# A change to a kernel

A Trainium2 kernel in Tile. Each change is traced through the code before it is run; then its result is given, and at the end why.

## The inputs

From the reference program:

~~~python
D_MODEL = 2048
BATCH = 1
SEQ = 512
DEPTH = 1
DEC_BATCH = 8
DEC_SEQ = 16
PAST_LEN = 512
CHUNK = 64
Q_BLOCK = 128
A_HEADS = 8
A_DK = 64
A_DV = 2 * A_DK
A_WIDTH = A_HEADS * A_DV
B_HEAD = 64
B_WIDTH = D_MODEL - A_WIDTH
B_HEADS = B_WIDTH // B_HEAD
W_RANK = 64
A_RANK = 64
G_RANK = 128
RW_COLS = 3 * B_WIDTH + W_RANK + A_RANK + G_RANK
RW_SPLITS = [B_WIDTH, 2 * B_WIDTH, 3 * B_WIDTH, 3 * B_WIDTH + W_RANK, 3 * B_WIDTH + W_RANK + A_RANK]
IN_COLS = 3 * A_WIDTH + RW_COLS
D_FF = 5632
FFN_CONV = 3
EPS = 1e-6
GN_EPS = 64e-5
kernel_name = 'hymba_diffattn_rwkv7_convffn_stream'
_first_inputs = setup_inputs
_narrow_inputs = setup_inputs
~~~

The reference program's inputs, by name, type and shape:

~~~text
x_prompt: float32 [1, 512, 2048]
x_sample: float32 [8, 16, 2048]
c_prompt: float32 [1, 2048]
c_sample: float32 [8, 2048]
cache_k: float32 [1, 8, 512, 8, 128]
cache_v: float32 [1, 8, 512, 8, 128]
state_wkv: float32 [1, 8, 16, 64, 64]
state_shift: float32 [1, 8, 3328]
state_ffn_conv: float32 [1, 8, 2, 11264]
w_ada: float32 [1, 2048, 12288]
b_ada: float32 [1, 12288]
g_pre_mix: float32 [1, 2048]
g_post_mix: float32 [1, 2048]
g_pre_ffn: float32 [1, 2048]
g_post_ffn: float32 [1, 2048]
w_in: float32 [1, 2048, 6400]
lam_q1: float32 [1, 64]
lam_k1: float32 [1, 64]
lam_q2: float32 [1, 64]
lam_k2: float32 [1, 64]
g_subln: float32 [1, 128]
mu_shift: float32 [1, 3328]
w0: float32 [1, 1024]
w_w2: float32 [1, 64, 1024]
a0: float32 [1, 1024]
w_a2: float32 [1, 64, 1024]
w_g2: float32 [1, 128, 1024]
k_k: float32 [1, 1024]
k_a: float32 [1, 1024]
r_k: float32 [1, 16, 64]
ln_x_w: float32 [1, 1024]
ln_x_b: float32 [1, 1024]
w_out: float32 [1, 2048, 2048]
w_up: float32 [1, 2048, 11264]
w_conv_ffn: float32 [1, 3, 11264]
w_down: float32 [1, 5632, 2048]
~~~

## The kernel

This version passes the check below. Parts that the changes do not touch are left out, as marked.

~~~python
import math
from contextlib import ExitStack
import concourse.bass as bass
import concourse.tile as tile
from concourse import mybir
from concourse._compat import with_exitstack
F32 = mybir.dt.float32
F16 = mybir.dt.float16
I32 = mybir.dt.int32
AF = mybir.ActivationFunctionType
ALU = mybir.AluOpType
AX = mybir.AxisListType
P = 128
D = 2048
KD = 16
TP = 512
NS = 8
TS = 16
T = TP + NS * TS
HN = ((0, 384), (384, 640))
HF = ((320, 640), (0, 320))
DFF = 5632
NPAIR = DFF // P
SECS = (6, 6, 6, 2, 6, 6, 6, 6)
HT = T // 2
NPE = 6
WS = 3
WF = 4
WH = 5
RING = 5
NE = 2
EPS = 1e-6
GN_EPS = 64e-5
SW = 64.0
SH = 16.0
INV = 1.0 / (SW * SH)
LAM_INIT = 0.8 - 0.6 * math.exp(-0.3 * 0)
C_DEC = math.exp(-0.5)
V_BADA = 0
V_GPM = 96
V_GPO = 112
V_GPF = 128
V_GPOF = 144
V_MU = 160
V_W0 = 186
V_A0 = 194
V_KK = 202
V_KA = 210
V_RK = 218
V_LNW = 226
V_LNB = 234
V_GSUB = 242
NV = V_GSUB + 1
C_BONE = 0
C_CEN = 128
C_MP = 256
C_MS = 320
C_SM = 384
C_DP = 386
C_DS = 450
C_SEL = 530
C_NEG = 539
C_LM = 795
C_E16 = 797
NC = 813
C_ID = NC
# ... lines 67 to 96 left out
class Interleave:
    SLACK = 0.4
    class Task:
        def __init__(self, gen, prio, t):
            self.gen, self.prio, self.t, self.want, self.held, self.send = gen, prio, t, None, [], None
    def __init__(self):
        self.on = False
        self.clk = 0.0
        self.eng = {"A": 0.0, "V": 0.0}
        self.cur = None
        self.tasks = []
        self.mk = None
        self.busy_pump = False
    def start(self, banks):
        self.on = True
        self.free_at = {b: 0.0 for b in banks}
        self.pinned = set()
    def off(self):
        self.on = False
    def pe(self, cost):
        self.clk += cost
        if self.cur:
            self.cur.t = self.clk + 0.2
    def op(self, e, cost):
        s = max(self.eng[e], self.cur.t if self.cur else self.clk)
        self.eng[e] = s + cost
        if self.cur:
            self.cur.t = self.eng[e] + 0.12
    def wait(self, us):
        if self.cur:
            self.cur.t = max(self.cur.t, self.clk) + us
    def spawn(self, gen, prio, t=None):
        if t is None:
            t = self.cur.t if self.cur else self.clk
        self.tasks.append(self.Task(gen, prio, t))
        self.tasks.sort(key=lambda z: z.prio)
    def take(self):
        b = min((b for b in self.free_at if b not in self.pinned), key=lambda b: self.free_at[b])
        self.pinned.add(b)
        return b
    def unpin(self, b):
        self.pinned.discard(b)
        self.free_at[b] = self.cur.t if self.cur else self.clk
    def ready(self, z, now):
        w = z.want
        if callable(w):
            return w()
        if z.t + self.SLACK > now:
            return False
        n = w[1] if isinstance(w, tuple) else (w or 0)
        return n <= sum(1 for b, t in self.free_at.items() if b not in self.pinned and t + self.SLACK <= now)
# ... lines 148 to 159 left out
        prev, self.cur = self.cur, z
# ... lines 161 to 168 left out
        self.cur = prev
    def pump(self):
        if not self.on or self.cur:
            return
        go = True
        while go:
            go = False
            for z in list(self.tasks):
                if self.ready(z, self.clk):
                    self.resume(z)
                    go = True
                    break
    def step(self):
        assert self.tasks
        self.pump()
        self.clk += 0.1
    def drain(self, cond):
        while not cond():
            self.step()
@with_exitstack
def layer_kernel(ctx: ExitStack, tc: tile.TileContext, xT, cT, vecs, consts, lamv, wada1, wada2,
# ... lines 190 to 193 left out
    def nm(s):
        uid[0] += 1
        return f"{s}_{uid[0]}"
    S = Interleave()
    MUL, ADD, SUB = ALU.mult, ALU.add, ALU.subtract
    def free(o):
        n = 1
        for d in o.shape[1:]:
            n *= d
        return n
    def mm(out, lhsT, rhs, start, stop):
        nc.tensor.matmul(out, lhsT, rhs, start=start, stop=stop, skip_group_check=True)
        n = free(out)
        if rhs.dtype == F16:
            S.pe(n / 2400 + 0.002)
        else:
            m = out.shape[0]
            S.pe(max(64, n) * 4 / 2400 / (4 if m <= 32 else 2 if m <= 64 else 1) + 0.005)
    def act(out, in_, func, scale=1.0, bias=0.0, accum=None):
        if accum is None:
            nc.scalar.activation(out, in_, func, scale=scale, bias=bias)
        else:
            nc.scalar.activation(out, in_, func, scale=scale, bias=bias, accum_out=accum)
        S.op("A", free(out) * 0.833e-3 + 0.22)
    def tt(out, a, b, op):
        nc.vector.tensor_tensor(out, a, b, op)
        S.op("V", free(out) * 1.04e-3 + 0.07)
    def ts(out, a, s1, s2=None, op0=ALU.mult, op1=None):
        if op1 is None:
            nc.vector.tensor_scalar(out, a, s1, None, op0)
        else:
            nc.vector.tensor_scalar(out, a, s1, s2, op0, op1)
        S.op("V", free(out) * 0.55e-3 + 0.07)
    def stt(out, a, s, b, op0, op1):
        nc.vector.scalar_tensor_tensor(out, a, s, b, op0, op1)
        S.op("V", free(out) * 1.04e-3 + 0.07)
    def cpy(out, a, psum=False):
        nc.vector.tensor_copy(out, a)
        S.op("V", free(out) * (1.04e-3 if psum else 0.55e-3) + 0.07)
    def rec(out, a):
        nc.vector.reciprocal(out, a)
        S.op("V", free(out) * 6.5e-3 + 0.07)
    def rmax(out, a):
        nc.vector.reduce_max(out, a, axis=AX.X)
        S.op("V", free(a) * 1.04e-3 + 0.07)
    cp = ctx.enter_context(tc.tile_pool(name="cp", bufs=1))
    dr = ctx.enter_context(tc.tile_pool(name="dr", bufs=1, space=bass.MemoryType.DRAM))
    pp = ctx.enter_context(tc.tile_pool(name="pp", bufs=1, space=bass.MemoryType.PSUM))
    wp = ctx.enter_context(tc.tile_pool(name="wp", bufs=1))
    ap_ = ctx.enter_context(tc.tile_pool(name="ap", bufs=1))
    def bank(i):
        return pp.tile([P, 512], F32, tag=f"b{i}", name=nm("ps"))
    S.mk = bank
    class Rot:
        def __init__(self, ids):
            self.ids, self.i = ids, 0
        def __call__(self):
            b = bank(self.ids[self.i % len(self.ids)])
            self.i += 1
            return b
    ident = cp.tile([P, P], F32, name="ident")
    ones = cp.tile([P, P], F32, name="ones")
    ggm = cp.tile([P, KD, 9], F32, name="ggm")
    gsf = cp.tile([P, KD, 9], F32, name="gsf")
    shf = cp.tile([P, KD, 9], F32, name="shf")
    ggf = cp.tile([P, KD, 9], F32, name="ggf")
    mxd = [dr.tile([P, 2, T], F16, name=f"mxd{i}") for i in range(KD)]
    x1d = dr.tile([P, KD, T], F32, name="x1d")
    def split(hl, st, n):
        act(hl[:, 0, :n], st[:, :n], AF.Copy, scale=SW)
        stt(hl[:, 1, :n], st[:, :n], SW, hl[:, 0, :n], MUL, SUB)
    wpools = [(wp, WS)]
    def unit(src, n):
        st = wp.tile([P, 1024], F32, tag="ws", bufs=WS, name=nm("ws"))
        nc.sync.dma_start(st[:, :n], src)
        hl = wp.tile([P, 2, 1024], F16, tag="wh", bufs=WH, name=nm("wh"))
        split(hl, st, n)
        return hl
    def gstep(ps, it, rhs, n0, n1, first, last):
        hl, kk, k = it
        n = n1 - n0
        wh_, wl_ = hl[:, 0, kk * P:(kk + 1) * P], hl[:, 1, kk * P:(kk + 1) * P]
        rh, rl = rhs(k, 0, n0, n1), rhs(k, 1, n0, n1)
        mm(ps[:, :n], wh_, rh, first, False)
        mm(ps[:, :n], wh_, rl, False, False)
        mm(ps[:, :n], wl_, rh, False, last)
    def gemm(ps, order, rhs, n0, n1):
        for i, it in enumerate(order):
            gstep(ps, it, rhs, n0, n1, i == 0, i == len(order) - 1)
            S.pump()
    def rsqrt(out, src, pool, tag):
        shp = list(src.shape)
        y = pool.tile(shp, F32, tag=tag + "y", name=nm("rsy"))
        t = pool.tile(shp, F32, tag=tag + "t", name=nm("rst"))
        hx = pool.tile(shp, F32, tag=tag + "h", name=nm("rsh"))
        ts(t.bitcast(I32), src.bitcast(I32), 1, None, ALU.arith_shift_right)
        ts(y.bitcast(I32), t.bitcast(I32), -1, 0x5F3759DF, MUL, ADD)
        ts(hx, src, -0.5)
        for it in range(3):
            tt(t, y, y, MUL)
            tt(t, t, hx, MUL)
            stt(out if it == 2 else y, t, 1.5, y, ADD, MUL)
    def split_act(hl, src, n0, n1):
        act(hl[:, 0, n0:n1], src, AF.Copy)
        tt(hl[:, 1, n0:n1], src, hl[:, 0, n0:n1], SUB)
    def sv(ap2):
        return ap2.rearrange("p (s t) -> p s t", t=TS)
    def sb(v):
        return v.unsqueeze(2).broadcast_to([P, NS, TS])
    hT = ap_.tile([P, KD, 2, T], F16, tag="A", name="hT")
    def rh_h(k, part, n0, n1):
        return hT[:, k, part, n0:n1]
    START = (49, 48, 24, 32, 40)
    mix_pool = ctx.enter_context(ExitStack())
    mc = mix_pool.enter_context(tc.tile_pool(name="mc", bufs=1))
    cst = mc.tile([P, NC], F32, name="cst")
    vec = mc.tile([P, NV], F32, name="vec")
    cta = mc.tile([P, KD, 32], F32, name="cta")
    ssh = mc.tile([P, 26, NS], F32, name="ssh")
    sho = mc.tile([P, 26, 9], F32, name="sho")
    w0h = mc.tile([P, 8], F32, name="w0h")
    a0h = mc.tile([P, 8], F32, name="a0h")
    nkk_v = mc.tile([P, 8], F32, name="nkk_v")
    ka2 = mc.tile([P, 8], F32, name="ka2")
    kb2 = mc.tile([P, 8], F32, name="kb2")
    gsub = mc.tile([P, 1], F32, name="gsub")
    lam = mc.tile([P, 1], F32, name="lam")
    dpl = mc.tile([P, 64], F32, name="dpl")
    dsl = mc.tile([P, 80], F32, name="dsl")
    lpa = mix_pool.enter_context(tc.tile_pool(name="lpa", bufs=1))
    def ext_tile():
        return lpa.tile([P, 1 + TP + NS * (TS + 1)], F32, tag="ext", bufs=3, name=nm("ext"))
    def ext_s(e):
        return e[:, 1 + TP:].rearrange("p (s t) -> p s t", t=TS + 1)
    def ext_mix(pool, e, idx, tag):
        es = ext_s(e)
        x = pool.tile([P, T], F32, tag=tag, name=nm(tag))
# ... lines 331 to 342 left out
    with ExitStack() as sx:
        sp = sx.enter_context(tc.tile_pool(name="sp", bufs=1))
        cin = sp.tile([P, KD, 9], F32, name="cin")
        gsm = sp.tile([P, KD, 9], F32, name="gsm")
        shm = sp.tile([P, KD, 9], F32, name="shm")
        lam_in = sp.tile([P, 4, 64], F32, name="lam_in")
        xs = [sp.tile([P, T], F32, name=f"x_{j}") for j in range(KD)]
# ... lines 350 to 359 left out
        cth = sp.tile([P, KD, 9], F32, name="cth")
        act(cth, cin, AF.Tanh, scale=0.5)
        ts(cth, cth, 0.5, 0.5, MUL, ADD)
        tt(cta[:, :, 0:9], cth, cin, MUL)
        acc = sp.tile([P, T], F32, name="sqs")
        for j in range(KD):
            sq = acc if j == 0 else sp.tile([P, T], F32, tag="sq", bufs=3, name=nm("sq"))
# ... lines 367 to 372 left out
        ms = sp.tile([P, 5], F32, name="ms")
        rs = sp.tile([P, 5], F32, name="rs")
        ts(ms, stb[:, 0:5], 1.0 / D, EPS, MUL, ADD)
        rsqrt(rs, ms, sp, "rq")
        rb = sp.tile([P, T], F32, name="rb")
        for n0, n1 in HN:
# ... lines 379 to 382 left out
        b1 = sp.tile([P, KD], F32, name="b1")
        g16 = sp.tile([P, KD], F32, name="g16")
# ... lines 385 to 393 left out
        for j in range(KD):
# ... lines 395 to 398 left out
            for a in range(4):
                w = sp.tile([P, 1024], F32, tag="wa", bufs=8, name=nm("wa"))
# ... lines 401 to 404 left out
            asb = sp.tile([P, 256], F32, tag="asb", bufs=2, name=nm("asb"))
# ... lines 406 to 411 left out
            xn = sp.tile([P, T], F32, tag="xn", bufs=2, name=nm("xn"))
            tt(xn, xs[j], rb, MUL)
            hf = sp.tile([P, T], F32, tag="hf", bufs=2, name=nm("hf"))
# ... lines 415 to 434 left out
        lpr = sp.tile([P, 2, 64], F32, name="lpr")
        lsm = sp.tile([P, 2], F32, name="lsm")
# ... lines 437 to 440 left out
        lco = sp.tile([P, 2], F32, name="lco")
        lam1 = sp.tile([P, 1], F32, name="lam1")
# ... lines 443 to 459 left out
    lp = mix_pool.enter_context(tc.tile_pool(name="lp", bufs=1, reuse_waits="tile"))
# ... lines 461 to 463 left out
    gb = Rot([0, 1])
    fl = set()
    def in_chunk(ci, evac):
        us = [unit(winT[ci, :, u * 1024:(u + 1) * 1024], 1024) for u in range(2)]
        order = [(us[k // 8], k % 8, k) for k in range(KD)]
        for h, (n0, n1) in enumerate(HN):
            ps = gb()
            gemm(ps, order, rh_h, n0, n1)
            evac(h, n0, n1, ps)
    def rw_in(ci):
        e = ext_tile()
        def ev(h, n0, n1, ps):
            if h == 0:
                act(e[:, 1:385], ps[:, 0:384], AF.Copy, scale=INV)
            else:
                act(e[:, 385:513], ps[:, 0:128], AF.Copy, scale=INV)
                act(ext_s(e)[:, :, 1:TS + 1], sv(ps[:, 128:256]), AF.Copy, scale=INV)
        in_chunk(ci, ev)
        return e
    HS = (slice(0, 64), slice(64, 128))
    HB = (slice(0, 32), slice(64, 96))
    HK = (slice(32, 64), slice(96, 128))
    HB16 = (slice(0, 16), slice(64, 80))
    NB = 10
    wrow = lp.tile([P, 20], F32, name="wrow")
    nc.vector.memset(wrow, 1.0)
    zer = lp.tile([P, T], F32, tag="pts", name="zer")
    nc.vector.memset(zer, 0.0)
    tds = [dr.tile([2 * NB, 32, 2, 32], F32, name=f"td{i}") for i in range(2)]
    for z in tds:
        nc.gpsimd.dma_start(z.rearrange("b (q t) u j -> (b q) (t u j)", q=4), zer[0:8 * NB, 0:512])
# ... lines 495 to 497 left out
    def on_halves(pst, fn):
        for (n0, n1), ps in zip(HN, pst):
            fn(ps[:, :n1 - n0], n0, n1)
    class Seg:
        def __init__(self):
            self.AR = lp.tile([P, NB, 64], F32, tag="AR", bufs=2, name=nm("AR"))
            self.GB = lp.tile([P, NB, 128], F32, tag="GB", bufs=2, name=nm("GB"))
            self.VT = lp.tile([P, NB, 64], F32, tag="VT", bufs=2, name=nm("VT"))
    def rwkv(c, er, ek, ev):
# ... lines 507 to 516 left out
        wl = lp.tile([P, 256], F32, tag="lora", bufs=2, name=nm("lora"))
        nc.sync.dma_start(wl, lora[c])
        L0 = lp.tile([P, T], F32, tag="L0", name=nm("L0"))
        L1 = lp.tile([P, T], F32, tag="L1", name=nm("L1"))
        th = lp.tile([P, T], F32, tag="th", name=nm("th"))
        nk = lp.tile([P, T], F32, tag="nk", name=nm("nk"))
        t2 = lp.tile([P, T], F32, tag="t2", name=nm("t2"))
        dcol = lp.tile([P, 24], F32, tag="dcol", bufs=2, name=nm("dcol"))
        bo = lp.tile([P, T], F32, tag="bo", bufs=2, name=nm("bo"))
        S.wait(3.0)
        pst = yield 2
        on_halves(pst, lambda ps, n0, n1: mm(ps, wl[0:64, 0:P], tw[0:64, n0:n1], True, True))
# ... lines 529 to 534 left out
        cur, nxt = L1, L0
# ... lines 536 to 543 left out
        act(Dc, L1, AF.Exp, scale=-0.5 * C_DEC)
        act(Rc, L1, AF.Exp, scale=0.5 * C_DEC)
# ... lines 546 to 548 left out
        sq = lp.tile([P, T], F32, tag="t2", name=nm("sq"))
# ... lines 550 to 557 left out
        act(t2, th, AF.Identity, scale=ka2[:, c:c + 1], bias=kb2[:, c:c + 1])
# ... lines 559 to 564 left out
        def bonus():
            pst = yield 2
            on_halves(pst, lambda ps, n0, n1: mm(ps, cst[:, C_BONE:C_BONE + P], t2[:, n0:n1], True, True))
            on_halves(pst, lambda ps, n0, n1: tt(bo[:, n0:n1], xv[:, n0:n1], ps, MUL))
            fl.add(("bonus", c))
        S.spawn(bonus(), 1)
        S.spawn(chain(c, wl, dcol, bo), 0)
        for s in range(2):
# ... lines 573 to 575 left out
            AR, GB, VT = sg_.AR, sg_.GB, sg_.VT
            BT = lp.tile([P, NB, 64], F32, tag="BT", name=nm("BT"))
# ... lines 578 to 599 left out
            gd = dr.tile([2 * NB, 32, 32], F32, tag="gd", bufs=2, name=nm("gd"))
# ... lines 601 to 632 left out
    def inverse(c, s, gd):
        GB, VT = segs[c, s].GB, segs[c, s].VT
        td = tds[s]
        S.wait(4.0)
        yield 0
        AU = lp.tile([4 * NB, 16, 16], F32, tag="AU", bufs=2, name=nm("AU"))
        TU = lp.tile([4 * NB, 2, 16, 16], F32, tag="TU", bufs=2, name=nm("TU"))
        for d in range(2):
            o = slice(16 * d, 16 * d + 16)
            nc.sync.dma_start(AU[2 * NB * d:2 * NB * d + 2 * NB], gd[:, o, o])
        X = TU[:, 0]
        tuf = TU.rearrange("p u t j -> p (u t j)")
        nc.gpsimd.memset(tuf, 0.0)
        nc.gpsimd.memset(tuf[:, 0:256:17], 1.0)
        S.wait(4.0)
        yield 0
        for k in range(15):
            n, m = 15 - k, k + 1
            tm = lp.tile([4 * NB, 64], F32, tag="fs", bufs=2, name=nm("fs"))
            tv = tm[:, 0:n * m].rearrange("p (t j) -> p t j", j=m)
            tt(tv, X[:, k:k + 1, 0:m].broadcast_to([4 * NB, n, m]),
               AU[:, k, k + 1:16].unsqueeze(2).broadcast_to([4 * NB, n, m]), MUL)
            tt(X[:, k + 1:16, 0:m], X[:, k + 1:16, 0:m], tv, ADD)
        cpy(TU[:, 1], X.rearrange("p t j -> p j t"))
        for d in range(2):
            o = slice(16 * d, 16 * d + 16)
            for u in range(2):
                nc.sync.dma_start(td[:, o, u, o], TU[2 * NB * d:2 * NB * d + 2 * NB, u])
        S.wait(4.0)
        yield 0
        for h in range(2):
            nc.sync.dma_start(VT[HB[h]], td[NB * h:NB * h + NB].rearrange("b t u j -> t b (u j)"))
        S.wait(4.0)
        yield 0
        ps, = yield 1
        UT = lp.tile([P, NB, 16], F32, tag="UT", name=nm("UT"))
        for i in range(NB):
            for h in range(2):
                mm(ps[HB[h], 16 * i:16 * i + 16], GB[HB16[h], i, 0:32], VT[HB16[h], i, 0:16], True, True)
        for h in range(2):
            stt(UT[HB[h]], ps[HB[h], 0:160].rearrange("p (b j) -> p b j", j=16), cst[HB[h], C_LM + 1:C_LM + 2],
                cst[HB[h], C_E16:C_E16 + 16].unsqueeze(1).broadcast_to([32, NB, 16]), MUL, ADD)
        ps, = yield 1
        for i in range(NB):
            for h in range(2):
                mm(ps[HB[h], 16 * i:16 * i + 16], VT[HB[h], i, 32:64], UT[HB[h], i, :], True, True)
        for h in range(2):
            cpy(VT[HB[h], :, 0:16], ps[HB[h], 0:160].rearrange("p (b j) -> p b j", j=16), psum=True)
# ... lines 681 to 690 left out
    def first(sg_, i, pc, rhs_s, w):
        N = 64 * w
        def vrep(h):
            v = sg_.VT[HK[h], i, :]
            return v if w == 1 else v.unsqueeze(1).broadcast_to([32, w, 64])
        for h in range(2):
            mm(pc[HB[h], 0:N], sg_.AR[HS[h], i, 0:32], rhs_s(h), True, False)
        for h in range(2):
            mm(pc[HK[h], 0:N], ident[HK[h], HK[h]], vrep(h), True, True)
        for h in range(2):
            mm(pc[HB[h], 0:N], sg_.GB[HK[h], i, 0:32], vrep(h), False, True)
    def streams(c, ys, dcol):
        sn = lp.tile([P, NS, 64], F32, tag="sn", name=nm("sn"))
# ... lines 704 to 706 left out
        GB, AR = sg_.GB, sg_.AR
        for q in range(4):
# ... lines 709 to 711 left out
            XV = lp.tile([P, 128], F32, tag="XVs", name=nm("XVs"))
# ... lines 713 to 731 left out
    def chain(c, wl, dcol, bo):
# ... lines 733 to 736 left out
        ys = lp.tile([P, T], F32, tag="ys", bufs=2, name=nm("ys"))
        S.spawn(streams(c, ys, dcol), 1)
        St = lp.tile([P, 64], F32, tag="S", bufs=3, name=nm("S"))
# ... lines 740 to 743 left out
        for b in range(16):
# ... lines 745 to 749 left out
            GB, AR = sg_.GB, sg_.AR
            pc, = yield 1
            first(sg_, i, pc, lambda h: St[HS[h], :], 1)
            XV = lp.tile([P, 64], F32, tag="XV", bufs=2, name=nm("XV"))
# ... lines 754 to 757 left out
            S2 = lp.tile([P, 64], F32, tag="S", bufs=3, name=nm("S"))
# ... lines 759 to 766 left out
        S.cur.t = max(S.cur.t, S.clk + 0.2)
# ... lines 768 to 777 left out
        sq = lp.tile([P, T], F32, tag="t3", name=nm("sqy"))
# ... lines 779 to 783 left out
        vs = lp.tile([P, 10], F32, tag="vs", name=nm("vs"))
        vr = lp.tile([P, 10], F32, tag="vr", name=nm("vr"))
        ts(vs, vp[:, 0:10], 1.0 / 64, GN_EPS, MUL, ADD)
        rsqrt(vr, vs, lp, "vq")
        for n0, n1 in HN:
# ... lines 789 to 794 left out
        act(ys, ys, AF.Identity, scale=vec[:, V_LNW + c:V_LNW + c + 1], bias=vec[:, V_LNB + c:V_LNB + c + 1])
# ... lines 796 to 800 left out
        hl = lp.tile([P, T], F32, tag="t3", name=nm("hl")).bitcast(F16).rearrange("p (u t) -> p u t", u=2)
# ... lines 802 to 804 left out
    qbd = [lp.tile([P, NS, 32], F32, name=f"qbd{i}") for i in range(2)]
    for z in qbd:
        nc.vector.memset(z, 0.0)
    def softmax(s_ps, n, pt, D_out, dmask, extra):
        mx = lp.tile([P, 2], F32, tag="mx", bufs=3, name=nm("mx"))
        sm = lp.tile([P, 2], F32, tag="sm", bufs=3, name=nm("sm"))
# ... lines 811 to 820 left out
        ts(D_out, dmask, sm[:, 0:1])
        S.wait(0.7)
    def sub_norm(osb, n, tag):
        ssq = lp.tile([P, n], F32, tag="ssq" + tag, name=nm("ssq"))
        rr = lp.tile([P, n], F32, tag="rr" + tag, name=nm("rr"))
        for i in range(n):
            jk = lp.tile([P, P], F32, tag="jk" + tag, name=nm("jk"))
# ... lines 828 to 831 left out
        for i in range(n):
            dg = lp.tile([P, P], F32, tag="dga" + tag, bufs=2, name=nm("dga"))
            ts(dg, ident, rr[:, i:i + 1])
            dgs.append(dg)
        S.wait(0.7)
        return dgs
    ring_src = [src for h in range(8) for g in range(2)
                for src in [ckT[h, 4 * g + i] for i in range(4)] + [cvN[h, g, k] for k in range(4)]]
    ring = []
    def ring_fill(n):
        if n < len(ring_src):
            z = lp.tile([P, 512], F32, tag="ckv", bufs=RING, name=nm("ckv"))
            src = ring_src[n]
            nc.sync.dma_start(z if len(src.shape) == 2 else z.rearrange("p (i d) -> p i d", d=P), src)
            ring.append((z, max(S.clk, S.cur.t if S.cur else 0.0) + 4.0))
    for n in range(RING):
        ring_fill(n)
    def attn_streams(h, qb, kT, vtk):
        osb = lp.tile([P, 2, P], F32, tag="osbs", name=nm("osbs"))
        for g in range(2):
# ... lines 852 to 863 left out
            nw = lp.tile([P, P], F32, tag="nw", name=nm("nw"))
            tt(nw, sp2[:, 0:P], cst[:, C_NEG + g * P:C_NEG + (g + 1) * P], ADD)
            pt = lp.tile([P, T], F32, tag="pts", name=nm("pts"))
            Dm = lp.tile([P, 80], F32, tag="Dms", name=nm("Dms"))
# ... lines 868 to 872 left out
            aT = lp.tile([P, 5, 80], F32, tag="aTs", name=nm("aTs"))
# ... lines 874 to 892 left out
        om = lp.tile([P, NS * TS], F32, tag="oms", name=nm("oms"))
        act(sv(om), tp[:, 0:256].rearrange("p (s t) -> p s t", t=32)[:, :, 0:16], AF.Copy, scale=gsub[:, 0:1])
        hl = lp.tile([P, 2, NS * TS], F16, tag="hls", name=nm("hls"))
# ... lines 896 to 898 left out
    def attn_prompt(h, g, osb, qT, kT, vtk):
        for q in range(g, 8, 2):
# ... lines 901 to 904 left out
            pt = lp.tile([P, 512], F32, tag=f"ptp{g}", name=nm("ptp"))
            Dm = lp.tile([P, 64], F32, tag=f"Dmp{g}", name=nm("Dmp"))
# ... lines 907 to 912 left out
            aT = lp.tile([P, 4, 64], F32, tag=f"aTp{g}", name=nm("aTp"))
# ... lines 914 to 925 left out
    def attn_prompt_end(h, osb):
        yield lambda: ("apq", h, 0) in fl and ("apq", h, 1) in fl
        om = ext_tile() if h == ALT else lp.tile([P, T], F32, tag="vT", name=nm("om"))
# ... lines 929 to 934 left out
        hl = lp.tile([P, TP], F32, tag="ptp0", name=nm("hlp")).bitcast(F16).rearrange("p (u t) -> p u t", u=2)
# ... lines 936 to 939 left out
    ALT = 6
    def attention(h, qb, qT, kT, vT):
        if h:
            yield lambda: attended(h - 1)
        vtk = lp.tile([P, 5, P], F32, tag="vtk", name=nm("vtk"))
# ... lines 945 to 949 left out
        osb = lp.tile([P, 4, P], F32, tag="osbp", name=nm("osbp"))
# ... lines 951 to 955 left out
    def attn_in(h):
# ... lines 957 to 959 left out
        else:
            qT = lp.tile([P, TP], F32, tag="qT", name=nm("qT"))
            kT = lp.tile([P, T], F32, tag="kT", name=nm("kT"))
            vT = lp.tile([P, T], F32, tag="vT", name=nm("vT"))
        def ev_q(hf, n0, n1, ps):
            if hf == 0:
                act(qT[:, 0:384], ps[:, 0:384], AF.Copy, scale=INV)
            else:
                act(qT[:, 384:512], ps[:, 0:128], AF.Copy, scale=INV)
                for m in range(2):
                    act(qb[HS[m], :, 16 * m:16 * m + 16], sv(ps[HS[m], 128:256]), AF.Copy, scale=INV)
        def ev_to(dst):
            def f(hf, n0, n1, ps):
                act(dst[:, n0:n1], ps[:, :n1 - n0], AF.Copy, scale=INV)
            return f
# ... lines 975 to 981 left out
    def ada():
        for i, out, g_off, kind in comps:
            acc = lp.tile([P, 512], F32, tag="acc", name=nm("acc"))
            for k in range(KD):
                ws = []
                for u in range(2):
                    w = wp.tile([P, 1024], F32, tag="ws", bufs=WS, name=nm("wa"))
                    nc.sync.dma_start(w, wada2[i, k, u])
                    ws.append(w)
                S.wait(6.0)
                ab, = yield 1
                for u in range(2):
# ... lines 994 to 1000 left out
                S.wait(5.5)
# ... lines 1002 to 1032 left out
    mt = ap_.tile([P, KD, 2, T], F16, tag="A", name="mt")
    there = [k for k in range(KD) if ("out", k - 8) in fl or ("as", k) in fl and ("ap", k) in fl]
    KORD = there + [k for k in range(KD) if k not in there]
    NT = len(there)
    def rh_m(k, part, n0, n1):
        return mt[:, k, part, n0:n1]
    def out_units(j):
        us = [unit(woutT[j, :, u * 1024:(u + 1) * 1024], 1024) for u in range(2)]
        return [(us[k // 8], k % 8, k) for k in KORD]
    def load_mt(ks):
        for k in ks:
            nc.sync.dma_start(mt[:, k], mxd[k])
# ... lines 1045 to 1048 left out
        for hf in range(2):
            early[j, hf] = (order, None)
    for hf in range(2):
        n0, n1 = HF[hf]
# ... lines 1053 to 1064 left out
    hp = ctx.enter_context(tc.tile_pool(name="hp", bufs=1, reuse_waits="tile"))
    FB = hp.tile([P, 7, 8, 2, HT], F16, tag="B", name="FB")
    op_pool = ctx.enter_context(ExitStack())
    op = op_pool.enter_context(tc.tile_pool(name="op", bufs=1, reuse_waits="tile"))
    mo = op.tile([P, KD, T], F32, name="mo")
    class SumSq:
        def __init__(self, pool, tags=("qa", "sq", "rbt"), ps=None):
            self.pool, self.acc, self.tags, self.ps, self.n = pool, None, tags, ps, 0
        def add(self, src):
            first = self.acc is None and self.ps is None
            sq = self.pool.tile([P, HT], F32, tag=self.tags[not first], bufs=2, name=nm("sq"))
            act(sq, src, AF.Square)
            if self.ps is not None:
                return sq
            if first:
                self.acc = sq
            else:
                nc.gpsimd.tensor_tensor(self.acc, self.acc, sq, ADD)
        def sum(self, sq, first, last):
            for i in range(5):
                mm(self.ps[0:64, i:i + 1], sq[:, 64 * i:64 * i + 64], ones[:, 0:1], first and i == 0, last)
        def rstd(self, ps=None):
            if self.ps is None:
                self.ps = ps
                self.sum(self.acc, True, True)
            rs = self.pool.tile([64, 5], F32, tag="rs", bufs=2, name=nm("rs"))
            ms = self.pool.tile([64, 5], F32, tag="ms", bufs=2, name=nm("ms"))
            ts(ms, self.ps[0:64, 0:5], 1.0 / D, EPS, MUL, ADD)
            rsqrt(rs, ms, self.pool, "nq")
            return rs
        def rows(self, ps, rs):
            for i in range(5):
                mm(ps[:, 64 * i:64 * i + 64], rs[:, i:i + 1].broadcast_to([64, P]), ident[0:64, 0:64], True, True)
            rb = self.pool.tile([P, HT], F32, tag=self.tags[2], bufs=2, name=nm("rbt"))
            act(rb, ps[:, :HT], AF.Copy)
            return rb
    def gate_add(out, src, res, gg, n0, n1):
        p1 = min(n1, TP) - n0
        stt(out[:, 0:p1], src[:, 0:p1], gg[:, 0:1], res[:, 0:p1], MUL, ADD)
        if n1 > TP:
            tt(sv(src[:, p1:n1 - n0]), sv(src[:, p1:n1 - n0]), sb(gg[:, 1:9]), MUL)
            tt(out[:, p1:n1 - n0], src[:, p1:n1 - n0], res[:, p1:n1 - n0], ADD)
    def form(i, k, src):
        split_act(FB[:, i, k], src, 0, HT)
    def post_mix(hf, sums):
        n0, n1 = HF[hf]
        S.wait(2.0)
        yield 0
        ps, = yield 1
        rs = sums.rstd(ps)
        ps, = yield 1
        rb = sums.rows(ps, rs)
# ... lines 1117 to 1122 left out
        for j in range(KD):
            xt = op.tile([P, HT], F32, tag="xt", bufs=3, name=nm("xt"))
            nc.sync.dma_start(xt, xT[:, j, n0:n1])
            m = mo[:, j, n0:n1]
            tt(m, m, rb, MUL)
            gate_add(m, m, xt, ggm[:, j, :], n0, n1)
            nc.sync.dma_start(x1d[:, j, n0:n1], m)
            t0 = S.cur.t
            sq = sums.add(m)
            if hf:
# ... lines 1133 to 1135 left out
            if j % 2:
                yield 0
        S.wait(2.0)
        yield 0
        if hf:
# ... lines 1141 to 1145 left out
        ps, = yield 1
        rb = sums.rows(ps, rs)
        for j in range(KD):
            m = mo[:, j, n0:n1]
            tt(m, m, rb, MUL)
            p1 = min(n1, TP) - n0
            act(m[:, 0:p1], m[:, 0:p1], AF.Identity, scale=gsf[:, j, 0:1], bias=shf[:, j, 0:1])
            if n1 > TP:
                z = sv(m[:, p1:])
                tt(z, z, sb(gsf[:, j, 1:9]), MUL)
                tt(z, z, sb(shf[:, j, 1:9]), ADD)
            if hf == 0:
                form(j // 8, j % 8, m)
        if hf:
            q = [[mo[:, j, a:b] for a, b in HF] for j in range(KD)]
            sub = nc.gpsimd.tensor_tensor
            for k in range(8):
                (b11, b12), (b21, b22) = q[k], q[8 + k]
                (sub if k % 2 else tt)(b11, b12, b11, SUB)
                form(3, k, b11)
            for k in range(8):
                (b11, b12), (b21, b22) = q[k], q[8 + k]
                sub(b12, b22, b12, SUB)
                form(5, k, b12)
            for k in range(8):
                form(2, k, q[8 + k][1])
            for k in range(8):
                (b11, b12), (b21, b22) = q[k], q[8 + k]
                sub(b22, b22, b11, SUB)
                form(4, k, b22)
            for k in range(8):
                (b11, b12), (b21, b22) = q[k], q[8 + k]
                sub(b21, b21, b22, SUB)
                form(6, k, b21)
        fl.add(("h2", hf))
    sums = [SumSq(op) for _ in HF]
    def out_done(j, hf, ps):
        n0, n1 = HF[hf]
        act(mo[:, j, n0:n1], ps[:, :HT], AF.Copy, scale=INV)
        sums[hf].add(mo[:, j, n0:n1])
    for hf, (n0, n1) in enumerate(HF):
# ... lines 1187 to 1195 left out
    for hf, (n0, n1) in enumerate(HF):
# ... lines 1197 to 1204 left out
        S.spawn(post_mix(hf, sums[hf]), 1, S.eng["A"])
    def product(ps, hl, i, first, last):
        for k in range(8):
            gstep(ps, (hl, k, k), lambda k, part, n0, n1: FB[:, i, k, part, :], 0, HT, first and k == 0, last and k == 7)
            S.pump()
    def wload(ci, u):
        st = wtile()
        nc.sync.dma_start(st, wupT[ci, :, u * 1024:(u + 1) * 1024])
        return st
    def wsplit(st):
        hl = wp.tile([P, 2, 1024], F16, tag="wh", bufs=WH, name=nm("wh"))
        split(hl, st, 1024)
        return hl
    def wtile():
        uid[1] += 1
        pool, bufs = wpools[uid[1] % len(wpools)]
        return pool.tile([P, 1024], F32, tag="ws", bufs=bufs, name=nm("ws"))
    S.drain(lambda: ("h2", 0) in fl)
    ea = ap_.tile([P, NPE, 2, HT], F32, tag="A", name="ea")
    for m in range(NPE):
        for u in range(2):
            ps = gb()
            product(ps, wsplit(wload(m, u)), u, True, True)
            act(ea[:, m, u], ps[:, :HT], AF.Copy, scale=INV)
    S.drain(lambda: not S.tasks)
    man.close()
    S.off()
    op_pool.close()
    fp = ctx.enter_context(tc.tile_pool(name="fp", bufs=1, reuse_waits="tile"))
    wpools += [(fp, WF), (fp, WF), (wp, WS), (fp, WF), (wp, WS), (fp, WF)]
    cwv = fp.tile([P, 264], F32, name="cwv")
    nc.sync.dma_start(cwv, cwT)
    EW = 2 + TP + NS * (TS + 2)
    ZW = EW - 2
    fb = Rot([2, 3, 4, 5, 6, 7, 0, 1])
    PS = TP - HT
    def half(t):
        return fp.tile([P, HT], F32, tag=t, bufs=2, name=nm(t))
    def up_pair(m, e1, e2):
        def to_first(fn, e):
            fn(e[:, 2 + HT:2 + TP], slice(0, PS), lambda z: z)
            fn(e[:, 2 + TP:].rearrange("p (s t) -> p s t", t=TS + 2)[:, :, 2:TS + 2], slice(PS, HT), sv)
        a11, a21, a22 = wload(m, 0), wload(44 + m, 0), wload(44 + m, 1)
        s1, s2 = wtile(), wtile()
        a12 = wload(m, 1)
        if m < NPE:
            p1 = ea[:, m, 0]
            to_first(lambda o, r, v: nc.gpsimd.tensor_tensor(o, v(ea[:, m, 0, r]), v(ea[:, m, 1, r]), ADD), e1)
        else:
            p1 = half("p1")
            a = fb()
            product(a, wsplit(a11), 0, True, True)
            act(p1, a[:, :HT], AF.Copy, scale=INV)
        nc.gpsimd.tensor_tensor(s1, a21, a22, ADD)
        c = fb()
        product(c, wsplit(s1), 3, True, True)
# ... lines 1261 to 1272 left out
        if m >= NPE:
            product(a, wsplit(a12), 1, False, True)
            to_first(lambda o, r, v: act(o, v(a[:, r]), AF.Copy, scale=INV), e1)
# ... lines 1276 to 1282 left out
    for si, npair in enumerate(SECS):
        acts = []
        hist = fp.tile([P, 2, 6, 2 * NS], F32, tag="hist", bufs=1, name=nm("hist"))
        last2 = fp.tile([P, 2, 6, 2 * (NS + 1)], F32, tag="last2", bufs=1, name=nm("last2"))
        for gv in range(2):
            nc.sync.dma_start(hist[:, gv, 0:npair, :], chist[:, 44 * gv + m0:44 * gv + m0 + npair, :])
        for m in range(npair):
            es2 = []
            for gv in range(2):
                e = fp.tile([P, EW], F32, tag="fe", bufs=3, name=nm("fe"))
# ... lines 1293 to 1298 left out
            for gv, e in enumerate(es2):
# ... lines 1300 to 1304 left out
                zt = fp.tile([P, EW], F32, tag="z", bufs=3, name=nm("z"))
# ... lines 1306 to 1314 left out
            ah = fp.tile([P, 2, T], F16, tag="act", bufs=7, name=nm("act"))
# ... lines 1316 to 1320 left out
        for gv in range(2):
            nc.gpsimd.dma_start(cvo[:, 44 * gv + m0:44 * gv + m0 + npair, :], last2[:, gv, 0:npair, :])
        rh_a = lambda k, part, n0, n1: acts[k][:, part, n0:n1]
        def down_units(j):
            st = wtile()
            n = npair * P
            nc.sync.dma_start(st[:, :n], wdnT[j, :, m0 * P:m0 * P + n])
            hl = wp.tile([P, 2, 1024], F16, tag="wh", bufs=WH, name=nm("wh"))
            split(hl, st, n)
            return [(hl, k, k) for k in range(npair)]
        f = f or ap_.tile([P, KD, T], F32, tag="A", name="f")
# ... lines 1332 to 1341 left out
        else:
            x1 = hp.tile([P, KD, T], F32, tag="B", name="x1")
# ... lines 1344 to 1367 left out
    xT = asc(x.reshape(T, KD, P).transpose(2, 1, 0))
# ... lines 1369 to 1395 left out
    return dict(xT=xT, cT=cT, vecs=vecs, consts=make_consts(), lamv=lamv, wada1=wada1, wada2=wada2, winT=winT,
                lora=lora, sshT=sshT, wkv0=wkv0, ckT=ckT, cvN=cvN, woutT=woutT, wupT=wupT, wdnT=wdnT, chist=chist, cwT=cwT)
_OUTS = [("yT", (P, KD, T)), ("kTo", (8, P, T)), ("vTo", (8, P, T)), ("wkvp", (8, P, 64)),
# ... lines 1399 to 1415 left out
def kernel(**inputs):
# ... lines 1417 to 1424 left out
    for name, a in lay.items():
        arrays[f"in_{name}"] = a
        args.append(nc.dram_tensor(f"in_{name}", a.shape, _mybir.dt.from_np(a.dtype), kind="ExternalInput").ap())
    for name, shape in _OUTS:
        args.append(nc.dram_tensor(f"out_{name}", shape, _mybir.dt.float32, kind="ExternalOutput").ap())
# ... lines 1430 to 1434 left out
~~~

## The check

Each version is built for the chip and then run in the instruction-level simulator with its race detector on. The run must end, and the outputs must be finite and agree with the reference within bounds. A version can fail by a data race, a semaphore race, a deadlock, NaN or inf, wrong values, a read of memory that it has not written, or a refusal by the build. The simulator fills memory that was never written with NaN and refuses most reads of bytes that still belong to an earlier tile. Tile gives a tile its slot at its first write; tiles of one tag take their slots in the order in which the code first writes them, while other ready work may be reordered; a deadlock over slots is found when the kernel is built.

## Change 1, to the kernel above

~~~diff
--- before.py
+++ after.py
@@ -23,7 +23,7 @@
 NPAIR = DFF // P
 SECS = (6, 6, 6, 2, 6, 6, 6, 6)
 HT = T // 2
-NPE = 6
+NPE = 4
 WS = 3
 WF = 4
 WH = 5
@@ -102,7 +102,7 @@
     def __init__(self):
         self.on = False
         self.clk = 0.0
-        self.eng = {"A": 0.0, "V": 0.0}
+        self.eng = {"A": 0.0, "V": 0.0, "P": 0.0}
         self.cur = None
         self.tasks = []
         self.mk = None
@@ -214,10 +214,15 @@
             nc.scalar.activation(out, in_, func, scale=scale, bias=bias)
         else:
             nc.scalar.activation(out, in_, func, scale=scale, bias=bias, accum_out=accum)
-        S.op("A", free(out) * 0.833e-3 + 0.22)
+        S.op("A", free(out) * 0.838e-3 + 0.09)
+        if S.cur:
+            S.cur.t += 0.13
     def tt(out, a, b, op):
         nc.vector.tensor_tensor(out, a, b, op)
         S.op("V", free(out) * 1.04e-3 + 0.07)
+    def ptt(out, a, b, op):
+        nc.gpsimd.tensor_tensor(out, a, b, op)
+        S.op("P", free(out) * 2.1e-3 + 0.1)
     def ts(out, a, s1, s2=None, op0=ALU.mult, op1=None):
         if op1 is None:
             nc.vector.tensor_scalar(out, a, s1, None, op0)
@@ -483,15 +488,10 @@
     HS = (slice(0, 64), slice(64, 128))
     HB = (slice(0, 32), slice(64, 96))
     HK = (slice(32, 64), slice(96, 128))
-    HB16 = (slice(0, 16), slice(64, 80))
     NB = 10
     wrow = lp.tile([P, 20], F32, name="wrow")
     nc.vector.memset(wrow, 1.0)
-    zer = lp.tile([P, T], F32, tag="pts", name="zer")
-    nc.vector.memset(zer, 0.0)
-    tds = [dr.tile([2 * NB, 32, 2, 32], F32, name=f"td{i}") for i in range(2)]
-    for z in tds:
-        nc.gpsimd.dma_start(z.rearrange("b (q t) u j -> (b q) (t u j)", q=4), zer[0:8 * NB, 0:512])
+    tds = [dr.tile([2 * NB, 32, 32], F32, name=f"td{i}") for i in range(2)]
     v16 = lambda z: z.rearrange("p (b t) -> p b t", t=16)
     v32 = lambda z: z.rearrange("p (b t) -> p b t", t=32)
     segs = {}
@@ -635,49 +635,30 @@
         td = tds[s]
         S.wait(4.0)
         yield 0
-        AU = lp.tile([4 * NB, 16, 16], F32, tag="AU", bufs=2, name=nm("AU"))
-        TU = lp.tile([4 * NB, 2, 16, 16], F32, tag="TU", bufs=2, name=nm("TU"))
-        for d in range(2):
-            o = slice(16 * d, 16 * d + 16)
-            nc.sync.dma_start(AU[2 * NB * d:2 * NB * d + 2 * NB], gd[:, o, o])
-        X = TU[:, 0]
-        tuf = TU.rearrange("p u t j -> p (u t j)")
-        nc.gpsimd.memset(tuf, 0.0)
-        nc.gpsimd.memset(tuf[:, 0:256:17], 1.0)
+        AU = lp.tile([P, 32, 32], F32, tag="AU", name=nm("AU"))
+        X = lp.tile([P, 32, 8], F32, tag="TU", name=nm("TU"))
+        xf = X.rearrange("p t j -> p (t j)")
+        nc.gpsimd.memset(xf, 0.0)
+        for g in range(4):
+            nc.sync.dma_start(AU[32 * g:32 * g + 2 * NB], gd)
+            nc.gpsimd.memset(xf[32 * g:32 * g + 32, 64 * g:64 * g + 64:9], 1.0)
         S.wait(4.0)
         yield 0
-        for k in range(15):
-            n, m = 15 - k, k + 1
-            tm = lp.tile([4 * NB, 64], F32, tag="fs", bufs=2, name=nm("fs"))
+        for k in range(31):
+            n, m = 31 - k, min(k + 1, 8)
+            tm = lp.tile([P, 192], F32, tag="fs", bufs=2, name=nm("fs"))
             tv = tm[:, 0:n * m].rearrange("p (t j) -> p t j", j=m)
-            tt(tv, X[:, k:k + 1, 0:m].broadcast_to([4 * NB, n, m]),
-               AU[:, k, k + 1:16].unsqueeze(2).broadcast_to([4 * NB, n, m]), MUL)
-            tt(X[:, k + 1:16, 0:m], X[:, k + 1:16, 0:m], tv, ADD)
-        cpy(TU[:, 1], X.rearrange("p t j -> p j t"))
-        for d in range(2):
-            o = slice(16 * d, 16 * d + 16)
-            for u in range(2):
-                nc.sync.dma_start(td[:, o, u, o], TU[2 * NB * d:2 * NB * d + 2 * NB, u])
+            ptt(tv, X[:, k:k + 1, 0:m].broadcast_to([P, n, m]),
+                AU[:, k, k + 1:32].unsqueeze(2).broadcast_to([P, n, m]), MUL)
+            ptt(X[:, k + 1:32, 0:m], X[:, k + 1:32, 0:m], tv, ADD)
+        for g in range(4):
+            nc.sync.dma_start(td[:, :, 8 * g:8 * g + 8], X[32 * g:32 * g + 2 * NB])
         S.wait(4.0)
         yield 0
         for h in range(2):
-            nc.sync.dma_start(VT[HB[h]], td[NB * h:NB * h + NB].rearrange("b t u j -> t b (u j)"))
+            nc.sync.dma_start(VT[HB[h], :, 0:32], td[NB * h:NB * h + NB].rearrange("b t j -> t b j"))
         S.wait(4.0)
         yield 0
-        ps, = yield 1
-        UT = lp.tile([P, NB, 16], F32, tag="UT", name=nm("UT"))
-        for i in range(NB):
-            for h in range(2):
-                mm(ps[HB[h], 16 * i:16 * i + 16], GB[HB16[h], i, 0:32], VT[HB16[h], i, 0:16], True, True)
-        for h in range(2):
-            stt(UT[HB[h]], ps[HB[h], 0:160].rearrange("p (b j) -> p b j", j=16), cst[HB[h], C_LM + 1:C_LM + 2],
-                cst[HB[h], C_E16:C_E16 + 16].unsqueeze(1).broadcast_to([32, NB, 16]), MUL, ADD)
-        ps, = yield 1
-        for i in range(NB):
-            for h in range(2):
-                mm(ps[HB[h], 16 * i:16 * i + 16], VT[HB[h], i, 32:64], UT[HB[h], i, :], True, True)
-        for h in range(2):
-            cpy(VT[HB[h], :, 0:16], ps[HB[h], 0:160].rearrange("p (b j) -> p b j", j=16), psum=True)
         yield lambda: ("rest", c, s) in fl
         pst = yield 2
         for i in range(NB):
@@ -998,7 +979,7 @@
                     cpy(acc, ab, psum=True)
                 else:
                     tt(acc, acc, ab, ADD)
-                S.wait(5.5)
+                S.wait(3.0)
                 yield 0
             tp, = yield 1
             for s in range(4):
@@ -1108,6 +1089,12 @@
         split_act(FB[:, i, k], src, 0, HT)
     def post_mix(hf, sums):
         n0, n1 = HF[hf]
+        xts = []
+        def xload(j):
+            xts.append(op.tile([P, HT], F32, tag="xt", bufs=8, name=nm("xt")))
+            nc.sync.dma_start(xts[-1], xT[:, j, n0:n1])
+        for j in range(6):
+            xload(j)
         S.wait(2.0)
         yield 0
         ps, = yield 1
@@ -1121,12 +1108,13 @@
         else:
             sums = SumSq(op)
         for j in range(KD):
-            xt = op.tile([P, HT], F32, tag="xt", bufs=3, name=nm("xt"))
-            nc.sync.dma_start(xt, xT[:, j, n0:n1])
+            if j + 6 < KD:
+                xload(j + 6)
+            xt = xts.pop(0)
             m = mo[:, j, n0:n1]
             tt(m, m, rb, MUL)
             gate_add(m, m, xt, ggm[:, j, :], n0, n1)
-            nc.sync.dma_start(x1d[:, j, n0:n1], m)
+            nc.gpsimd.dma_start(x1d[:, j, n0:n1], m)
             t0 = S.cur.t
             sq = sums.add(m)
             if hf:
@@ -1145,39 +1133,59 @@
             rs = sums.rstd(ps)
         ps, = yield 1
         rb = sums.rows(ps, rs)
+        t0 = S.cur.t
+        if hf:
+            for k in range(8):
+                S.cur.t = t0
+                b11, b12, b22, c12, c22 = parts(k)
+                stt(b12, b12, gsf[:, k, 0:1], rb, MUL, MUL)
+                stt(b11, b12, c12, b11, ADD, SUB)
+                form(3, k, b11)
+            for k in range(8):
+                S.cur.t = t0
+                b11, b12, b22, c12, c22 = parts(k)
+                stt(b22, b22, gsf[:, 8 + k, 0:1], rb, MUL, MUL)
+                act(FB[:, 2, k, 0], b22, AF.Identity, bias=c22)
+                stt(FB[:, 2, k, 1], b22, c22, FB[:, 2, k, 0], ADD, SUB)
+            yield 0
+            fl.add(("h2", 1))
+            for k in range(8):
+                S.cur.t = t0
+                b11, b12, b22, c12, c22 = parts(k)
+                stt(b12, b22, dsh[:, k:k + 1], b12, ADD, SUB)
+                form(5, k, b12)
+                yield 0
+            for k in range(8):
+                S.cur.t = t0
+                b11, b12, b22, c12, c22 = parts(k)
+                stt(b22, b22, c22, b11, ADD, SUB)
+                form(4, k, b22)
+                yield 0
+            for k in range(8):
+                S.cur.t = t0
+                b21, b22 = mo[:, 8 + k, HF[0][0]:HF[0][1]], parts(k)[2]
+                nc.gpsimd.tensor_tensor(b21, b21, b22, SUB)
+                form(6, k, b21)
+                yield 0
+            return
         for j in range(KD):
+            S.cur.t = t0
             m = mo[:, j, n0:n1]
             tt(m, m, rb, MUL)
-            p1 = min(n1, TP) - n0
+            p1 = TP - n0
             act(m[:, 0:p1], m[:, 0:p1], AF.Identity, scale=gsf[:, j, 0:1], bias=shf[:, j, 0:1])
-            if n1 > TP:
-                z = sv(m[:, p1:])
-                tt(z, z, sb(gsf[:, j, 1:9]), MUL)
-                tt(z, z, sb(shf[:, j, 1:9]), ADD)
-            if hf == 0:
-                form(j // 8, j % 8, m)
-        if hf:
-            q = [[mo[:, j, a:b] for a, b in HF] for j in range(KD)]
-            sub = nc.gpsimd.tensor_tensor
-            for k in range(8):
-                (b11, b12), (b21, b22) = q[k], q[8 + k]
-                (sub if k % 2 else tt)(b11, b12, b11, SUB)
-                form(3, k, b11)
-            for k in range(8):
-                (b11, b12), (b21, b22) = q[k], q[8 + k]
-                sub(b12, b22, b12, SUB)
-                form(5, k, b12)
-            for k in range(8):
-                form(2, k, q[8 + k][1])
-            for k in range(8):
-                (b11, b12), (b21, b22) = q[k], q[8 + k]
-                sub(b22, b22, b11, SUB)
-                form(4, k, b22)
-            for k in range(8):
-                (b11, b12), (b21, b22) = q[k], q[8 + k]
-                sub(b21, b21, b22, SUB)
-                form(6, k, b21)
-        fl.add(("h2", hf))
+            z = sv(m[:, p1:])
+            tt(z, z, sb(gsf[:, j, 1:9]), MUL)
+            tt(z, z, sb(shf[:, j, 1:9]), ADD)
+            form(j // 8, j % 8, m)
+        S.cur.t = max(S.eng["A"], S.eng["V"])
+        yield 0
+        fl.add(("h2", 0))
+    def parts(k):
+        (a0, a1), (b0, b1) = HF
+        return mo[:, k, a0:a1], mo[:, k, b0:b1], mo[:, 8 + k, b0:b1], shf[:, k, 0:1], shf[:, 8 + k, 0:1]
+    dsh = op.tile([P, 8], F32, name="dsh")
+    tt(dsh, shf[:, 8:16, 0], shf[:, 0:8, 0], SUB)
     sums = [SumSq(op) for _ in HF]
     def out_done(j, hf, ps):
         n0, n1 = HF[hf]
@@ -1219,13 +1227,31 @@
         uid[1] += 1
         pool, bufs = wpools[uid[1] % len(wpools)]
         return pool.tile([P, 1024], F32, tag="ws", bufs=bufs, name=nm("ws"))
+    ea = ap_.tile([P, NPE, 4, HT], F32, tag="A", name="ea")
+    first_half = [(m, u, gv) for m in range(NPE) for u in range(2) for gv in range(2)]
+    loads = [(44 * gv + m, u) for m, u, gv in first_half] * 2
+    hls, pg = [], {}
+    def next_unit():
+        if loads:
+            hls.append(wsplit(wload(*loads.pop(0))))
+        return hls.pop(0)
+    hls.append(wsplit(wload(*loads.pop(0))))
     S.drain(lambda: ("h2", 0) in fl)
-    ea = ap_.tile([P, NPE, 2, HT], F32, tag="A", name="ea")
-    for m in range(NPE):
-        for u in range(2):
-            ps = gb()
-            product(ps, wsplit(wload(m, u)), u, True, True)
-            act(ea[:, m, u], ps[:, :HT], AF.Copy, scale=INV)
+    for m, u, gv in first_half:
+        if u == 0:
+            pg[gv] = gb()
+        ps = pg[gv]
+        product(ps, next_unit(), u, u == 0, True)
+        act(ea[:, m, 2 * gv + u], ps[:, :HT], AF.Copy, scale=INV)
+    S.drain(lambda: ("h2", 1) in fl)
+    for m, u, gv in first_half:
+        if u == 0:
+            pg[gv] = gb()
+        ps = pg[gv]
+        product(ps, next_unit(), 3 - u, u == 0, u == 1)
+        if u:
+            c = ea[:, m, 2 * gv]
+            stt(c, ps[:, :HT], INV, c, MUL, ADD)
     S.drain(lambda: not S.tasks)
     man.close()
     S.off()
@@ -1244,17 +1270,18 @@
         def to_first(fn, e):
             fn(e[:, 2 + HT:2 + TP], slice(0, PS), lambda z: z)
             fn(e[:, 2 + TP:].rearrange("p (s t) -> p s t", t=TS + 2)[:, :, 2:TS + 2], slice(PS, HT), sv)
+        if m < NPE:
+            for e, z in ((e1, 0), (e2, 2)):
+                to_first(lambda o, r, v: nc.gpsimd.tensor_copy(o, v(ea[:, m, z + 1, r])), e)
+                nc.gpsimd.tensor_copy(e[:, 2:2 + HT], ea[:, m, z])
+            return
         a11, a21, a22 = wload(m, 0), wload(44 + m, 0), wload(44 + m, 1)
         s1, s2 = wtile(), wtile()
         a12 = wload(m, 1)
-        if m < NPE:
-            p1 = ea[:, m, 0]
-            to_first(lambda o, r, v: nc.gpsimd.tensor_tensor(o, v(ea[:, m, 0, r]), v(ea[:, m, 1, r]), ADD), e1)
-        else:
-            p1 = half("p1")
-            a = fb()
-            product(a, wsplit(a11), 0, True, True)
-            act(p1, a[:, :HT], AF.Copy, scale=INV)
+        p1 = half("p1")
+        a = fb()
+        product(a, wsplit(a11), 0, True, True)
+        act(p1, a[:, :HT], AF.Copy, scale=INV)
         nc.gpsimd.tensor_tensor(s1, a21, a22, ADD)
         c = fb()
         product(c, wsplit(s1), 3, True, True)
@@ -1270,9 +1297,8 @@
         stt(q, b[:, :HT], INV, p1, MUL, ADD)
         stt(t, d[:, :HT], INV, q, MUL, ADD)
         tt(e2[:, 2:2 + HT], t, p5, ADD)
-        if m >= NPE:
-            product(a, wsplit(a12), 1, False, True)
-            to_first(lambda o, r, v: act(o, v(a[:, r]), AF.Copy, scale=INV), e1)
+        product(a, wsplit(a12), 1, False, True)
+        to_first(lambda o, r, v: act(o, v(a[:, r]), AF.Copy, scale=INV), e1)
         tt(a12, a12, s2, SUB)
         product(c, wsplit(a12), 2, False, True)
         stt(e1[:, 2:2 + HT], c[:, :HT], INV, q, MUL, ADD)
~~~

### Trace

1. The hunks in order.
 - `NPE` goes 6 to 4.
 - `Interleave.eng` gains "P"; the `act` cost model changes and adds 0.13 to `S.cur.t`; new helper `ptt` (GpSimd tensor_tensor).
 - `HB16`, `zer` and its DMAs go; `tds` becomes [20, 32, 32] DRAM.
 - `inverse` is rewritten: `AU` [P,32,32], `X` [P,32,8] on tag TU, `fs` [P,192], 31 steps on GpSimd, `td` written whole, `VT[..., 0:32]` loaded; two PSUM rounds removed.
 - `ada` waits 3.0 in place of 5.5.
 - `post_mix` prefetches `xt` (bufs 8), stores `x1d` from gpsimd, rewrites the second normalisation; `parts` and `dsh` are new.
 - `ea` becomes [P,4,4,HT] with two passes over the first pairs; `up_pair` returns early for m < NPE.

2. Cost model. `eng` now has the key that `S.op("P", ...)` looks up. These numbers steer emission order; they are not semaphores, and Tile derives the waits from accesses. No missing wait comes from them alone.

3. Removal of `zer` and the old `td` layout. Formerly blocks of `td` outside the two diagonal 16x16 squares were read, so zeros were laid down first. Now the write is `td[:, :, 8 * g:8 * g + 8]` for g = 0..3, covering columns 0..31 of all 32 rows of all 20 blocks. The read `td[NB * h:NB * h + NB]` is therefore covered. `zer` shared tag "pts" with attention, whose own `pt` tiles are written separately; printed lines show no other use of `zer`. `HB16` is used in printed code only in the removed matmuls; lines 681-690 of `inverse` are left out.

4. Recurrence layout. Is the identity placed correctly? `xf[32*g:32*g+32, 64*g:64*g+64:9]` sets flat 64g + 9j for j = 0..7. With row length 8, row t = 8g + j has index 8(8g + j) + j = 64g + 9j. So group g holds columns 8g..8g+7 of the identity. The two memsets overlap, but on tracked bytes of one tile.

5. Trips of the loop. k = 0: n = 31, m = 1, 31 elements. k = 7: n = 24, m = 8, 192 elements, exactly the width of `tm`. k = 6 gives 25*7 = 175; k = 30 gives 1*8. For group 0, column j is nonzero only from row j, so m = min(k+1, 8) loses nothing. For g >= 1 all eight columns are handled once k >= 8, and rows below 8g are zero. The arithmetic on the wanted rows is right, and `VT` columns 0..31 receive the whole inverse, which the removed PSUM rounds formerly completed.

6. Who writes `AU`? The lines are
 `AU = lp.tile([P, 32, 32], F32, tag="AU", ...)`
 and `nc.sync.dma_start(AU[32 * g:32 * g + 2 * NB], gd)`.
 NB = 10, so the DMAs write partitions 0..19, 32..51, 64..83 and 96..115. `gd` has 20 blocks, matching. Partitions 20..31, 52..63, 84..95 and 116..127 receive nothing.

7. Who reads `AU`? `AU[:, k, k + 1:32].unsqueeze(2).broadcast_to([P, n, m])` covers all 128 partitions. At k = 0 it reads `AU[:, 0, 1:32]`, including row 20. Is there a memset of `AU`? The hunk's memsets name `xf` only, and the stretch from the tile's creation to this read is fully printed. The old code used [4*NB, ...], 40 partitions, with d = 0 and 1 writing 0..19 and 20..39, so every row read was written. The new 32-partition spacing opened the holes.

8. Could the holes hold an old, valid value? Tag AU has one slot in `lp`; every tile of the tag writes the same 80 partitions, so none ever fills the rest. `lp` opens after `sp` closes, so the bytes are either never written or belong to a tile of an earlier pool. The check names NaN for the former and refusal for the latter. The bad lanes do not reach `td`, because `X[32 * g:32 * g + 2 * NB]` is what is stored and GpSimd elementwise work stays in its partitions. The outputs would thus be finite if such a read were tolerated; the read itself remains one of unwritten memory.

9. `post_mix` prefetch. Six loads go ahead, 8 slots exist, and `xload(j + 6)` precedes the use of j, so one half alone holds at most 7. If half 1 starts early and holds 6, two slots still rotate for half 0, whose vector work on loaded tiles does not wait for the later loads. No cycle appears from the printed lines; 1117-1122 and 1133-1135 are left out.

10. Second normalisation, half 1. HF gives `b11` = columns 320:640, `b12` and `b22` = 0:320. FB 3 is b12 + c12 - b11, FB 2 is b22 + c22, FB 5 is b22 + (c22 - c12) - b12 with `dsh` supplying the difference, FB 4 is b22 + c22 - FB3's source, FB 6 is b21 minus that. All equal the old formulas. Half 1 spans 0:320 < 512, so the scalar gain for the prompt is enough. Operands of the `stt` lines are SBUF with [P,1] scalars, and GpSimd touches only SBUF.

11. First pairs. First pass: `product(ps, ..., u, u == 0, True)`; gv 0 and 1 use banks 0 and 1. Slot 2gv holds W0·FB0, slot 2gv+1 the sum with W1·FB1, which `to_first` copies. Second pass: W0·FB3 + W1·FB2 is added to slot 2gv: W0(FB0 + FB3) + W1·FB2, the wanted other half. `loads` has 32 entries, one consumed ahead; 32 calls of `next_unit` pop exactly 32. FB 2 and 3 are emitted before `("h2", 1)` is set. `ea` reuses tag A and is first written after `mt` is done.

12. Weighing. The one fault found is certain on every schedule: the first `ptt` of the first `inverse` reads partitions of `AU` that nothing wrote. It is met long before `post_mix` or the feed-forward code. Forecast: the simulator stops on a read of unwritten or foreign bytes; NaN on the way is the nearest alternative label, and a pass is possible only if dead lanes are tolerated.

Verdict before the run: it reads memory that it has not written, or goes out of bounds (chance of passing: 12 in 100).

### Result

The version read memory that it had not written, or went out of bounds.

~~~text
RuntimeError: Attempt to read data for sbuf tensor AU_275_2172 (id: 294) accessed memory that's potentially conflicting with
  - xn_160_1357 (line 417, id: 202)
~~~

## Trying a fix

Steps 6 to 8 found this fault. The message names a read of `AU` on bytes still owned by `xn`, a tile of the closed pool `sp`. A repair that keeps these reads must supply valid values in partitions 20..31, 52..63, 84..95 and 116..127 before the first `ptt`.

~~~diff
--- before.py
+++ after.py
@@ -640,4 +640,5 @@
         xf = X.rearrange("p t j -> p (t j)")
         nc.gpsimd.memset(xf, 0.0)
+        nc.gpsimd.memset(AU.rearrange("p t j -> p (t j)"), 0.0)
         for g in range(4):
             nc.sync.dma_start(AU[32 * g:32 * g + 2 * NB], gd)
~~~

The whole `AU` tile is now written first, and the four DMAs then replace 80 partitions, ordered after the memset by their overlap. The idle partitions multiply by zero and are never stored. No byte is added to the pools. The remaining risk is a fault the first one hid: the partition-offset memsets of `xf`, the left-out tail of `inverse`, or the rewritten `post_mix` and first pairs, whose algebra appears right. A pass is more likely than not. Chance of passing: 77 in 100.

The patched version passed the check.

The pass confirms that writing all 128 partitions of `AU` cures the refused read and that it hid no second fault that this check finds; the patched version was not run on a chip. The patch only quiets the check: the lanes that it zeroes are never stored, so every stored value is the same with or without it. The 32-row spacing and the 31 steps on GpSimd stay. Given up is the DMAs' freedom to start before a GpSimd write of the whole tile. No run tested the offset memsets of `xf` alone.

## Why change 1 failed

The check states the deciding rule: the simulator refuses most reads of bytes that still belong to an earlier tile; this read was refused although its result is not used. Before the change, the dense `4 * NB` rows protected these lines, since two DMAs wrote 0–19 and 20–39 and the reads stopped at 40.

On a chip the stale lanes stay in their own partitions: the Trainium skill's GPSIMD page says that each core works on its own partitions in elementwise work. The stores take only `X[32 * g:32 * g + 2 * NB]`, so those lanes never reach `td`. For this read, only the checker objects.

The trace in hindsight. The forecast was right, and steps 6 to 8 decided it. Step 8 left open whether the bytes were unwritten or foreign; the message settles it as foreign. Its point that the bad lanes are not stored agrees with the code.

Step 11's count "one consumed ahead; 32 calls of `next_unit` pop exactly 32" holds for `hls` but not for `loads`. The list has 16 × 2 = 32 entries; the early append takes one, so `next_unit` pops 31 from `loads`. Its 32nd call finds `loads` empty, and 32 units come off `hls`.

Steps 3 and 9 rested partly on left-out lines. The first run stopped at `AU`, so of the later code only the build had been tested. The patched version keeps every other hunk and passed, which agrees with the conclusions of steps 9 to 11 but proves none of them alone.

To carry over. When a change spreads rows to 32-partition groups so that one instruction can cover all 128, compare the partitions each load writes with those the first compute instruction reads; under this check, which refuses most such reads, gap rows that the instruction reads will mostly need a write even if their results are discarded.
